# A change to a kernel

A Trainium2 kernel in raw Bass. Each change is traced through the code before it is run; then its result is given, and at the end why.

## The inputs

From the reference program:

~~~python
D_MODEL = 1024
BATCH = 1
SEQ = 1024
DEPTH = 1
CHUNK = 64
PLE_DIM = 256
EPS = 1e-6
LRU_WIDTH = D_MODEL // 2
LRU_BLOCKS = 8
LRU_BLOCK = LRU_WIDTH // LRU_BLOCKS
CONV_WIDTH = 4
LRU_C = 8.0
N_Q_HEADS = 8
N_KV_HEADS = 2
HEAD_DIM = 64
Q_GROUP = N_Q_HEADS // N_KV_HEADS
WINDOW = 128
WINDOW_CHUNKS = WINDOW // CHUNK
ATTN_WIDTH = N_Q_HEADS * HEAD_DIM
KV_WIDTH = N_KV_HEADS * HEAD_DIM
MIX_WIDTH = LRU_WIDTH + ATTN_WIDTH
IN_WIDTH = 2 * LRU_WIDTH + ATTN_WIDTH + 2 * KV_WIDTH
D_FF = 4 * D_MODEL
NEG_INF = -1e30
kernel_name = "hymba_rglru_swa_sink_alibi_block"
_drawn_inputs = setup_inputs
def setup_inputs(seed: int = 0) -> dict:
    key = jax.random.key(seed)
    ks = jax.random.split(key, 24)
    f32 = jnp.float32
    def nrm(k, shape, scale):
        return jax.random.normal(k, shape, f32) * scale
    def gain(k, shape):
        return 1.0 + 0.05 * jax.random.normal(k, shape, f32)
    a0 = jax.random.uniform(ks[10], (DEPTH, LRU_WIDTH), f32, 0.9, 0.999)
    base = a0 ** (1.0 / LRU_C)
    lam = jnp.log(base) - jnp.log1p(-base)
    return {
        "x": nrm(ks[0], (BATCH, SEQ, D_MODEL), 1.0),
        "p": nrm(ks[1], (DEPTH, BATCH, SEQ, PLE_DIM), 1.0),
        "g_mix": gain(ks[2], (DEPTH, D_MODEL)),
        "w_in": nrm(ks[3], (DEPTH, D_MODEL, IN_WIDTH), D_MODEL ** -0.5),
        "w_conv": nrm(ks[4], (DEPTH, CONV_WIDTH, LRU_WIDTH), CONV_WIDTH ** -0.5),
        "b_conv": nrm(ks[5], (DEPTH, LRU_WIDTH), 0.02),
        "w_lru_a": nrm(ks[6], (DEPTH, LRU_BLOCKS, LRU_BLOCK, LRU_BLOCK), LRU_BLOCK ** -0.5),
        "b_lru_a": nrm(ks[7], (DEPTH, LRU_WIDTH), 0.02),
        "w_lru_i": nrm(ks[8], (DEPTH, LRU_BLOCKS, LRU_BLOCK, LRU_BLOCK), LRU_BLOCK ** -0.5),
        "b_lru_i": nrm(ks[9], (DEPTH, LRU_WIDTH), 0.02),
        "lru_lambda": lam,
        "sinks": nrm(ks[11], (DEPTH, N_Q_HEADS), 0.5),
        "g_lru_out": gain(ks[12], (DEPTH, LRU_WIDTH)),
        "g_attn_out": gain(ks[13], (DEPTH, ATTN_WIDTH)),
        "w_out": nrm(ks[14], (DEPTH, MIX_WIDTH, D_MODEL), MIX_WIDTH ** -0.5),
        "g_ffn": gain(ks[15], (DEPTH, D_MODEL)),
        "w_ff1": nrm(ks[16], (DEPTH, D_MODEL, D_FF), D_MODEL ** -0.5),
        "w_ff2": nrm(ks[17], (DEPTH, D_FF, D_MODEL), D_FF ** -0.5),
        "g_ple": gain(ks[18], (DEPTH, D_MODEL)),
        "w_ple_gate": nrm(ks[19], (DEPTH, D_MODEL, D_MODEL), D_MODEL ** -0.5),
        "w_ple_proj": nrm(ks[20], (DEPTH, PLE_DIM, D_MODEL), PLE_DIM ** -0.5),
        "g_final": gain(ks[21], (D_MODEL,)),
    }
def setup_inputs(seed=0):
    import zlib
    import numpy as np
    out = dict(_drawn_inputs(seed))
    spreads = {}
    factors = {'b_lru_a': 21.369, 'b_lru_i': 8.0, 'g_ple': 25.929}
    for name, (base, spread) in spreads.items():
        noise = np.random.default_rng([zlib.crc32(name.encode()), seed]).standard_normal(out[name].shape)
        drawn = base * np.exp(spread * noise) if base else spread * noise
        out[name] = __import__('jax').numpy.asarray(drawn.astype(out[name].dtype))
    for name, factor in factors.items():
        out[name] = (out[name] * factor).astype(out[name].dtype)
    return out
~~~

## The kernel

This version passes the check below. Parts that the changes do not touch are left out, as marked.

~~~python
from contextlib import ExitStack
import numpy as np
import concourse.bass as bass
from concourse import mybir
F32 = mybir.dt.float32
F32R = mybir.dt.float32r
ALU = mybir.AluOpType
ACT = mybir.ActivationFunctionType
AX = mybir.AxisListType
P = 128
SEQ = 1024
D = 1024
# ... lines 13 to 15 left out
LT = LRU // P
ATT = D // 2
HD = 64
NQ, NKV = 8, 2
CHUNK = 64
KVW = NKV * HD
# ... lines 22 to 50 left out
FIRST_FF = ((1, 2, 0, 3), (4, 5, 1, 2))
GATE_AT = [7, 10, 13, 16]
# ... lines 53 to 83 left out
SUM_BANKS = (0, 1, 3, 2)
# ... lines 85 to 92 left out
VEC = {}
for _name, _n in (("g_mix", KD), ("w_conv", 4 * LT), ("b_conv", LT), ("b_lru_a", LT), ("b_lru_i", LT),
                  ("lru_lambda", LT), ("g_lru_out", LT), ("g_attn_out", LT), ("g_ffn", KD), ("g_ple", KD),
                  ("g_final", KD), ("sinks", 8)):
    VEC[_name] = slice(sum(v.stop - v.start for v in VEC.values()), sum(v.stop - v.start for v in VEC.values()) + _n)
NVEC = sum(v.stop - v.start for v in VEC.values())
def build(nc, x, p, vectors, gates_w, w_in, w_out, w_ff1, w_ff2, w_ple_gate, w_ple_proj, alibi, out):
    ctx = ExitStack()
    with ctx:
        KB = 1024
        base = -(-(nc.sbuf_base) // 32) * 32
        def at(name, offset, shape, dt=F32):
            return nc.alloc_sbuf_tensor_at(name, shape, dt, offset=base + offset)
        def sem(name):
            return ctx.enter_context(nc.semaphore(name))
        XT, HH, HL, WH, WL, ST = 0, 32 * KB, 64 * KB, 96 * KB, 112 * KB, 128 * KB
        T, Y, G, Q = 144 * KB, 160 * KB, 176 * KB, 192 * KB
        KV = 208 * KB
        xT = at("xT", XT, [P, KD, SEQ])
        h_hi = at("h_hi", HH, [P, KD, SEQ], F32R)
        h_lo = at("h_lo", HL, [P, KD, SEQ], F32R)
        w_hi = at("w_hi", WH, [P, 2, PIECE], F32R)
# ... lines 115 to 120 stand in the diff
        lru_i = at("lru_i", T + 4 * KB, [P, SEQ])
        lru_u = at("lru_u", T + 8 * KB, [P, SEQ])
        lane = at("lane", T + 12 * KB, [P, LT + 1, SEQ])
        gl = at("gl", G, [P, LT, SEQ])
        r_lru = at("r_lru", G + 12 * KB, [P, SEQ])
        qT = at("qT", Q, [P, SEQ // CHUNK, LT, CHUNK])
        kT = at("kT", KV, [P, PAD + SEQ])
        vT = at("vT", KV + 4 * (PAD + SEQ), [P, PAD + SEQ])
        v_first = at("v_first", T + 8 * KB, [P, SEQ // CHUNK // 2, P])
        v_second = at("v_second", Y + 12 * KB, [P, SEQ // CHUNK // 2, P])
        prob = at("prob", G, [P, 2, 1024])
        probT = at("probT", G + 8 * KB, [P, 1024])
        bias = at("bias", G + 12 * KB, [P, 512])
        r_ffn = at("r_ffn", ST + 3 * 4 * HP, [P, SEQ])
        raw = ((at("raw00", G, [P, LT, HALF]), at("raw01", T, [P, LT, HALF])),
               (at("raw10", T + 8 * KB, [P, LT, HALF]), at("raw11", Q, [P, LT, HALF])))
        usq = at("usq", KV + 4 * (PAD + SEQ), [P, 2, HALF])
        u22 = at("u22", Y + 12 * KB, [P, 2, HALF])
        w1_raw = (at("w1_raw0", WL + 8 * KB, [P, PIECE]), at("w1_raw1", WL, [P, PIECE]))
        slot_at = (WH + 8 * KB, WH + 12 * KB, ST, ST + 4 * KB, ST + 8 * KB, Y, Y + 4 * KB)
        slot_hi = [at(f"slot_hi{i}", o, [P, LT, P], F32R)[:, :, :] for i, o in enumerate(slot_at)]
        slot_lo = [at(f"slot_lo{i}", o + 2 * KB, [P, LT, P], F32R)[:, :, :] for i, o in enumerate(slot_at)]
        s2_raw = at("s2_raw", slot_at[1] + 2 * KB, [P, LT, P])[:, :, :]
        s4_raw = at("s4_raw", Y + 8 * KB, [P, LT, P])[:, :, :]
        s1_raw = at("s1_raw", Y + 10 * KB, [P, LT, P])[:, :, :]
        w2_set = at("w2_set", WH, [P, 2, D])
        late_set = [at(f"late_set{i}", HL + 8 * KB * i, [P, 2, D]) for i in range(len(LATE_SETS))]
        ring_at = (WL + 8 * KB, WL, WH + 8 * KB, WH, T, T + 8 * KB, G, G + 8 * KB, Y, Y + 8 * KB, Q, Q + 8 * KB)
        left_hi = [at(f"left_hi{i}", o, [P, HALF], F32R) for i, o in enumerate(ring_at)]
        left_lo = [at(f"left_lo{i}", o + 2 * KB, [P, HALF], F32R) for i, o in enumerate(ring_at)]
        left_raw = [at(f"left_raw{i}", o + 2 * KB, [P, HALF]) for i, o in enumerate(ring_at)]
        right_hi = [at(f"right_hi{i}", o + 4 * KB, [P, HALF], F32R) for i, o in enumerate(ring_at)]
        right_lo = [at(f"right_lo{i}", o + 6 * KB, [P, HALF], F32R) for i, o in enumerate(ring_at)]
        right_raw = [at(f"right_raw{i}", o + 6 * KB, [P, HALF]) for i, o in enumerate(ring_at)]
# ... lines 155 to 162 left out
        t_hi = {1: at("t1_hi", G + 8 * KB, [P, LT, HALF], F32R), 2: at("t2_hi", T, [P, LT, HALF], F32R),
                3: h_hi[:, 0:LT, 0:HALF], 4: at("t4_hi", Q + 8 * KB, [P, LT, HALF], F32R)}
        t_lo = {1: at("t1_lo", G, [P, LT, HALF], F32R), 2: at("t2_lo", T + 8 * KB, [P, LT, HALF], F32R),
                3: h_lo[:, 0:LT, 0:HALF], 4: at("t4_lo", Q, [P, LT, HALF], F32R)}
# ... lines 167 to 169 left out
        pT = at("pT", T + 8 * KB, [P, 2, SEQ])
        pT_hi = at("pT_hi", T, [P, 2, SEQ], F32R)
        pT_lo = at("pT_lo", T + 8 * KB, [P, 2, SEQ], F32R)
        pw_hi = at("pw_hi", G + 8 * KB, [P, PIECE], F32R)
# ... lines 174 to 176 left out
        gt = at("gt", Q, [P, 2, HALF])
        r_fin = at("r_fin", KV, [P, SEQ])
        sq2 = at("sq2", Q + 4 * KB, [P, RING, HALF])
        acc2 = at("acc2", KV + 4 * (PAD + SEQ), [P, SEQ])
        total_lo = at("total_lo", T + 4 * KB, [P, SEQ], F32R)
        lru_total_hi = at("lru_total_hi", Y + 12 * KB, [P, SEQ], F32R)
        att_total_hi = at("att_total_hi", T + 12 * KB, [P, SEQ], F32R)
# ... lines 184 to 189 left out
                            ("lam", [P, 6, LT]), ("nmax", [P, 2, 8]), ("smax", [P, 2, 8]),
                            ("esink", [P, 2, 8]), ("den", [P, 2, 8])):
            small[name] = at(name, at_byte, shape)
            if name == "r_mix":
                mix_total_hi = at("mix_total_hi", at_byte, shape, F32R)
            at_byte += -(-4 * int(np.prod(shape[1:])) // 32) * 32
        r_mix, ident, ones, vec = (small[n] for n in ("r_mix", "ident", "ones", "vec"))
        relu = at("relu", KV + 2 * 4 * (PAD + SEQ), [P, 2, HALF])
        ones_r = at("ones_r", at_byte, [P, P], F32R)
        nsink, eps, lam = (small[n] for n in ("nsink", "eps", "lam"))
        nmax, smax, esink, den = (small[n] for n in ("nmax", "smax", "esink", "den"))
        (v_mix, v_conv, v_bconv, v_ba, v_bi, v_lam, v_lru, v_att, v_ffn, v_ple, v_fin, sink) = (
            vec[:, VEC[n]] for n in VEC)
        c_tanh, c_exp = lam[:, 4, :], lam[:, 5, :]
        bank = [ctx.enter_context(nc.psum_tensor(f"bank{i}", [P, HALF], F32)) for i in range(8)]
        x_in = [sem(f"x_in{i}") for i in range(8)]
        stage_in = [sem(f"stage_in{i}") for i in range(STAGES)]
        vec_in, gatew_in, bias_in, p_in = sem("vec_in"), sem("gatew_in"), sem("bias_in"), sem("p_in")
        pw_in, pw_high, pw_ready, pp_kept = sem("pw_in"), sem("pw_high"), sem("pw_ready"), sem("pp_kept")
        last_square = sem("last_square")
        first_w_in, first_x_in, third_x_in, last_done = (
            sem(n) for n in ("first_w_in", "first_x_in", "third_x_in", "last_done"))
# ... lines 212 to 217 stand in the diff
        main_done, gates_done, ss_done, vt_done, s_done, pt_done, o_done, ff1_done, gate_done, ple_done = (
            sem(n) for n in ("main_done", "gates_done", "ss_done", "vt_done", "s_done", "pt_done", "o_done",
                             "ff1_done", "gate_done", "ple_done"))
        w_high, h_high, sq_done, rms_done, lam_exp, gates_sig, lru_tanh, lru_exp, lru_root = (
            sem(n) for n in ("w_high", "h_high", "sq_done", "rms_done", "lam_exp", "gates_sig", "lru_tanh",
                             "lru_exp", "lru_root"))
        gelu_done, vt_read, exp_done, pt0_read, pp_high, gate_sig, x_scaled = (
            sem(n) for n in ("gelu_done", "vt_read", "exp_done", "pt0_read", "pp_high", "gate_sig", "x_scaled"))
        dve_chain, lam_abs, lam_ready, h_ready, main_free, conv_done, lru_m2, state_done = (
            sem(n) for n in ("dve_chain", "lam_abs", "lam_ready", "h_ready", "main_free", "conv_done", "lru_m2",
                             "state_done"))
        y_done, y_normed, s_read, max_done, den_done, pt1_read, o_read, pads_ready = (
            sem(n) for n in ("y_done", "y_normed", "s_read", "max_done", "den_done", "pt1_read", "o_read",
                             "pads_ready"))
        att_normed, ffn_scaled, ffn_high, ffn_ready = (
            sem(n) for n in ("att_normed", "ffn_scaled", "ffn_high", "ffn_ready"))
        w1_in = (sem("w1_in0"), sem("w1_in1"))
        w1_high, w1_split, s_made, prod_done = (sem(n) for n in ("w1_high", "w1_split", "s_made", "prod_done"))
        w2_in, w2_made, w2_spilled = (sem(n) for n in ("w2_in", "w2_made", "w2_spilled"))
        late_in, late_made = sem("late_in"), sem("late_made")
        p1_read, p5_read, u2_made, c22_made, c12_made, c21_made = (
            sem(n) for n in ("p1_read", "p5_read", "u2_made", "c22_made", "c12_made", "c21_made"))
        u_scaled, u_squared, u_summed = sem("u_scaled"), sem("u_squared"), sem("u_summed")
        spilled_b22, spilled_t12, spilled_b21, spilled_b11 = (
            sem(n) for n in ("spilled_b22", "spilled_t12", "spilled_b21", "spilled_b11"))
        r_banked, t_banked, step_done = sem("r_banked"), sem("t_banked"), sem("step_done")
        ring_in = [sem(f"ring_in{i}") for i in range(8)]
        left_high, left_ready, right_high, right_ready = (
            sem(n) for n in ("left_high", "left_ready", "right_high", "right_ready"))
        t_made, t_high, t_ready = ({i: sem(f"{n}{i}") for i in (1, 2, 3, 4)} for n in ("t_made", "t_high", "t_ready"))
        fin_diagonal, fin_spread, fin_kept = (sem(n) for n in ("fin_diagonal", "fin_spread", "fin_kept"))
        y_added, pp_ready, gate_scaled, x_gated, fin_ready = (
            sem(n) for n in ("y_added", "pp_ready", "gate_scaled", "x_gated", "fin_ready"))
        def half(hf):
            return slice(hf * HALF, (hf + 1) * HALF)
# ... lines 253 to 282 left out
        def total_rest(eng, n):
            src, hi, lo = total_parts(n)
            eng.wait_ge(total_high, SPLIT_SUMS.index(n) + 1)
            eng.tensor_tensor(lo, src, hi, ALU.subtract).then_inc(total_low, 1)
# ... lines 287 to 294 left out
        def yl(j):
            return lane[:, j, :]
# ... lines 297 to 304 left out
        def main_bank(g):
            if g < L0:
                if g < 8:
                    return bank[g], None
                return bank[g % IN_BANKS], g - 8 if g < 12 else g - IN_BANKS
            if g < A0:
                i = (g - L0) % OUT_BANKS
                if g - L0 < OUT_BANKS:
                    return bank[i], max(q for q in range(L0) if q % IN_BANKS == i)
                return bank[i], g - OUT_BANKS
            if g == A0:
                return bank[6], None
            i = A_BANKS[(g - A0) % 4]
            if g == A0 + 4:
                return bank[i], max(q for q in range(L0, A0) if (q - L0) % OUT_BANKS == i)
            if g - A0 < 4:
                return bank[i], max(q for q in range(L0, A0) if (q - L0) % OUT_BANKS == i) if i < OUT_BANKS else None
            return bank[i], g - 4
        def in_group(g):
            if g < 8:
                return (g % 4) // 2, g // 4, g % 2
            return g // 4, (g % 4) // 2, g % 2
# ... lines 327 to 332 stand in the diff
            if n < 2:
                eng.wait_ge(main_done, 6 + 2 * n)
            elif n < IN_PIECES:
                eng.wait_ge(main_done, 4 * (n + 1))
            elif n < IN_PIECES + 2:
                eng.wait_ge(main_done, L0 + 8 * (n - IN_PIECES + 1))
            else:
                eng.wait_ge(main_done, A0 + 12 + 4 * (n - IN_PIECES - 2))
        def tokens(part):
            return slice(PARTS[part][0], sum(PARTS[part]))
        def span(n):
            return (half(n % 2), HALF) if n < SS_FIN else (tokens(n - SS_FIN), PARTS[n - SS_FIN][1])
        def ring_tile(ring, q):
            return ring[:, q % RING, :] if q < SQ_BY[SS_FIN] else ring[:, q % RING, 0:PARTS[LAST][1]]
        def result(k, part):
            return xT[:, k, tokens(part)]
        def cell(q):
            m, t = CELLS[q]
            first, width = GATE_TOKENS[t]
            return m, t, slice(first, first + width), width
        def scaled(k):
            return xT[:, k, tokens(LAST)]
# ... lines 355 to 378 left out
        block = ctx.enter_context(nc.Block())
        @block.sync
        def _(sp):
# ... lines 382 to 404 left out
            for n in range(2, IN_PIECES):
                load_piece(n, w_in, n)
                if n == 2:
                    sp.dma_start(gate_w[:, :, :, :], gates_w).then_inc(gatew_in, 16)
            load_piece(IN_PIECES, w_out, 0)
            sp.wait_ge(y_normed, LT)
            sp.dma_start(bias[:, :], alibi).then_inc(bias_in, 16)
# ... lines 412 to 476 left out
            def sp_block(b, u_before, w1_next, w2_out, w2_next, u_at):
                spill_b21((b[0] - 1, b[1], b[2]), u_before)
                if w1_next is not None:
                    sp.wait_ge(w1_split, at_block(b, PRODUCTS, -PRODUCTS))
                    load_w1(w1_next, b[0] % 2)
                if w2_out is not None:
                    spill_w2(b, w2_out)
                spill_b22(b, u_b22[u_at])
                if w2_out is not None:
# ... lines 486 to 554 left out
            for part in range(LAST):
                for pair in range(KD // 2):
                    k = 2 * pair
                    sp.wait_ge(out_ready[k], part + 1)
                    sp.wait_ge(out_ready[k + 1], part + 1)
                    sp.dma_start(out_tiles[:, k:k + 2, tokens(part)], result(slice(k, k + 2), part)
# ... lines 561 to 567 left out
            sp.wait_ge(last_done, 16 * (len(SP_STORES) + len(ACT_STORES)))
        @block.gpsimd
        def _(pool):
            pool.memset(ident[:, :], 0.0).then_inc(pool_chain, 1)
            pool.memset(ones[:, :], 1.0).then_inc(consts, 1)
            pool.memset(eps[:, :], EPS).then_inc(consts, 1)
            pool.wait_ge(pool_chain, 1)
            pool.affine_select(out=ident[:, :], in_=ident[:, :], compare_op=ALU.not_equal, fill=1.0,
                               base=0, pattern=[[-1, P]], channel_multiplier=1).then_inc(consts, 1)
            def low(s):
                n, h = place(s)
                pool.wait_ge(w_high, s + 1)
                o = h * HP
                lo, hi = w_lo[:, slot(n), o:o + HP], w_hi[:, slot(n), o:o + HP]
                pool.tensor_tensor(lo, stage[:, s % STAGES, :], hi, ALU.subtract).then_inc(w_split, 1)
            def sums(n, ring, total):
                for i in range(SQ_TILES[n]):
                    add_square(pool, n, i, ring, total)
            def probs(u):
                pool.wait_ge(den_done, u + 1)
                e = prob[:, u % 2, :].rearrange("p (b k) -> p b k", k=P)
                pool.tensor_tensor(e, e, den[:, u % 2, :].unsqueeze(2).to_broadcast([P, 8, P]),
# ... lines 590 to 595 stand in the diff
                total_rest(pool, n)
            pool.wait_ge(w_split, 2 * 7)
            low(2 * 7)
            low(2 * 7 + 1)
            for u in range(UNITS):
                if u == 3:
                    low(2 * 8)
                    low(2 * 8 + 1)
                probs(u)
                if u == 6:
                    low(2 * 9)
                    low(2 * 9 + 1)
                if u == UNITS - 3:
                    total_rest(pool, SS_ATT)
            low(2 * 10)
            low(2 * 10 + 1)
            sums(SS_FFN, sq, acc)
            total_rest(pool, SS_FFN)
            def w1_prepare(b, e, use):
                raw = w1_raw[e]
                a11, a21, a12, a22 = (w1_quarter(raw, q) for q in range(4))
                def low(i):
                    pool.wait_ge(w1_high, at_block(b, PRODUCTS, i + 1 - 2 * PRODUCTS))
                    pool.tensor_tensor(slot_lo[i], w1_left(raw, i), slot_hi[i], ALU.subtract).then_inc(w1_split, 1)
# ... lines 620 to 624 left out
                pool.tensor_tensor(a21, a11, a21, ALU.subtract).then_inc(s_made, 1)
# ... lines 626 to 628 left out
                pool.tensor_tensor(s2_raw, s1_raw, a11, ALU.subtract).then_inc(s_made, 1)
                pool.wait_ge(s_made, at_block(b, 4, -5))
                pool.tensor_tensor(s4_raw, a12, s2_raw, ALU.subtract).then_inc(s_made, 1)
# ... lines 632 to 642 left out
            for s in range(STEPS):
                o = ring_slot(s)
                pool.wait_ge(left_high, s + 1)
                pool.tensor_tensor(left_lo[o][:, :], left_raw[o][:, :], left_hi[o][:, :], ALU.subtract
# ... lines 647 to 677 left out
        @block.tensor
        def _(pe):
            def passes(o, whi, wlo, hh, hl, first, last, onto=False):
                pe.matmul(o, whi, hh, start=first, stop=False, skip_group_check=onto)
                pe.matmul(o, whi, hl, start=False, stop=False, skip_group_check=onto)
                return pe.matmul(o, wlo, hh, start=False, stop=last, skip_group_check=onto)
            def group(g, n, kt, m, hf, k_h, h_first, ready, middle=None):
# ... lines 685 to 687 left out
                if before is not None:
                    pe.wait_ge(main_free, before + 1)
                for k in range(kt):
# ... lines 691 to 694 left out
                    if h_first is not None:
                        pe.wait_ge(h_ready, h_first + k + 1)
                    if middle is not None and k == kt // 2:
# ... lines 698 to 701 left out
                    last = passes(o, sl[0], sl[1], hh, hl, k == 0, k == kt - 1)
                last.then_inc(main_done, 1)
            def first_half():
# ... lines 705 to 717 left out
                for s in range(4):
# ... lines 719 to 721 left out
                    for k in range(4 * h + (s == 0), 4 * h + 4):
                        if s == 0 and k == 2:
                            pe.wait_ge(w_split, 1)
                        if n == 0:
                            pe.wait_ge(h_ready, H_MIX + k + 1)
                        for m in range(2):
                            c = k * 256 + m * P
                            last = passes(bank[2 * n + m][:, :], w_hi[:, n, c:c + P], w_lo[:, n, c:c + P],
                                          h_hi[:, k, half(0)], h_lo[:, k, half(0)], k == 0, k == KD - 1)
                            if k == KD - 1:
                                last.then_inc(main_done, 1)
            def sum_rows(n, total, b):
                if n >= 1:
                    pe.wait_ge(rms_done, n)
                tok, width = span(n)
                if n in SPLIT_SUMS:
                    _, hi, lo = total_parts(n)
                    pe.wait_ge(ones_ready, 1)
                    pe.wait_ge(total_low, SPLIT_SUMS.index(n) + 1)
                    pe.matmul(bank[b][:, 0:width], ones_r[:, :], hi, start=True, stop=False)
                    pe.matmul(bank[b][:, 0:width], ones_r[:, :], lo, start=False, stop=True).then_inc(ss_done, 1)
                else:
                    pe.wait_ge(sq_used, SQ_BY[n])
# ... lines 745 to 764 stand in the diff
                if i >= 2:
                    pe.wait_ge(vt_read, i - 1)
                else:
                    pe.wait_ge(gates_sig, 16)
                for c in range(4 * i, 4 * i + 4):
                    last = pe.transpose(bank[6 + i % 2][:, (c % 4) * P:(c % 4 + 1) * P],
                                        vT[:, c * CHUNK:c * CHUNK + P], ident[:, :])
                last.then_inc(vt_done, 1)
            def scores(u):
                pe.wait_ge(main_free, IN_GROUPS - (0 if u >= UNITS // 2 else 2))
                if u >= 1:
                    pe.wait_ge(s_read, 2 * u)
                else:
                    pe.wait_ge(rms_done, SS_LRU + 2)
                for cp in range(2):
                    c = 2 * u + cp
                    for a in range(2):
                        for g in range(NKV):
                            r = slice(g * HD, (g + 1) * HD)
                            last = pe.matmul(bank[4 + g][:, (2 * cp + a) * P:(2 * cp + a + 1) * P],
                                             qT[r, c, 2 * a:2 * a + 2, :].rearrange("p a q -> p (a q)"),
                                             kT[r, c * CHUNK:c * CHUNK + P], start=True, stop=True)
                            if cp == 1 and a == 1:
                                last.then_inc(s_done, 1)
            def turn_p(u):
                pe.wait_ge(p_ready, u + 1)
                for g in range(NKV):
# ... lines 792 to 795 left out
                    for i in range(4):
                        last = pe.transpose(bank[6 + g][:, i * P:(i + 1) * P],
                                            prob[:, u % 2, (4 * g + i) * P:(4 * g + i + 1) * P], ident[:, :])
                    last.then_inc(pt_done, 1)
            def values(u):
# ... lines 801 to 808 left out
                for cp in range(2):
                    v, c = v_win(2 * u + cp)
                    for g in range(NKV):
                        last = pe.matmul(value_bank(u)[g * HD:(g + 1) * HD, cp * 256:(cp + 1) * 256],
                                         v[:, c, g * HD:(g + 1) * HD],
                                         probT[:, g * 512 + cp * 256:g * 512 + (cp + 1) * 256],
                                         start=True, stop=True)
                last.then_inc(o_done, 1)
# ... lines 817 to 821 left out
            for g in range(4, IN_GROUPS):
# ... lines 823 to 828 left out
                if g - 1 in GATE_AT:
                    middle = lambda: gates(GATE_AT.index(g - 1))
# ... lines 831 to 865 left out
            def product(b, i):
# ... lines 867 to 875 left out
                for k in range(LT):
                    last = passes(o, slot_hi[i][:, k, :], slot_lo[i][:, k, :], hh[:, k, :], hl[:, k, :],
                                  i < 4 and k == 0, k == LT - 1, i >= 4)
                last.then_inc(prod_done, 1)
            pe.wait_ge(rms_done, SS_ATT + 2)
            for b in range(PLAIN):
                pe.wait_ge(w_split, 2 * (FF_FIRST + b + 1))
                for hf in range(2):
# ... lines 884 to 887 left out
                    for k, m in [(k, m) for k in range(KD) for m in range(2)]:
# ... lines 889 to 892 left out
                        last = passes(bank[FIRST_FF[b][2 * hf + m]][:, :], w_hi[:, n, c:c + P], w_lo[:, n, c:c + P],
                                      h_hi[:, k, half(hf)], h_lo[:, k, half(hf)], k == 0, k == KD - 1)
                        if k == KD - 1:
                            last.then_inc(ff1_done, 1)
# ... lines 897 to 913 left out
            for s in range(STEPS):
# ... lines 915 to 922 left out
                for m in range(LT):
# ... lines 924 to 926 left out
                    last = passes(bank[4 * (i % 2) + SUM_BANKS[m]][:, :], left_hi[o][:, m * P:(m + 1) * P],
                                  left_lo[o][:, m * P:(m + 1) * P], right_hi[o][:, :], right_lo[o][:, :], n == 0,
                                  n == FF_BLOCKS - 1)
                last.then_inc(step_done, 1)
            pe.wait_ge(y_added, ADDS_BY[5])
            sum_rows(SS_PLE, acc2, 7)
            def gate(q, middle=None):
# ... lines 934 to 940 left out
                for i, k in enumerate(PLE_ORDER[t > 0]):
# ... lines 942 to 945 left out
                    if middle is not None and i == 1:
                        middle()
                    c = k * 256 + (m % 2) * P
                    last = passes(o, w_hi[:, slot(n), c:c + P], w_lo[:, slot(n), c:c + P],
                                  h_hi[:, k, tok], h_lo[:, k, tok], i == 0, i == KD - 1)
                last.then_inc(gate_done, 1)
            def project(j, m, tok, width):
# ... lines 953 to 966 left out
                for k in range(2):
                    c = k * D + m * P
                    last = passes(o[:, 0:width], pw_hi[:, c:c + P], pw_lo[:, c:c + P],
                                  pT_hi[:, k, tok], pT_lo[:, k, tok], k == 0, k == 1)
                last.then_inc(ple_done, 1)
# ... lines 972 to 990 left out
            def column_sums(c, src, first, last):
                return pe.matmul(bank[FIN_BANKS[c]][:, 0:1], src[:, c * P:(c + 1) * P], ones[:, 0:1], start=first, stop=last)
# ... lines 993 to 1007 left out
        @block.scalar
        def _(act):
            def high(s):
# ... lines 1011 to 1014 left out
                act.activation(hi, stage[:, s % STAGES, :], ACT.Copy).then_inc(w_high, 1)
            def stage_count(s):
                return 16 * (s // STAGES + 1)
            def split_high(i, src, scale, k, hf):
# ... lines 1019 to 1021 left out
                if scale is None:
                    act.activation(dst, src, ACT.Copy).then_inc(h_high, 1)
                else:
                    act.activation(dst, src, ACT.Copy, scale=scale).then_inc(h_high, 1)
# ... lines 1026 to 1032 left out
            def total_head(n):
                src, hi, _ = total_parts(n)
                act.wait_ge(sq_used, SQ_BY[n])
                act.activation(hi, src, ACT.Copy).then_inc(total_high, 1)
            def root(n, b, dst, width):
                act.wait_ge(ss_done, n + 1)
                tok, cols = span(n)
                act.activation(dst[:, tok], bank[b][:, 0:cols], ACT.Sqrt, bias=eps[:, 0:1],
# ... lines 1041 to 1046 left out
            act.activation(w_hi[:, 0, 0:QP], stage[:, 0, 0:QP], ACT.Copy).then_inc(first_high, 1)
# ... lines 1048 to 1059 left out
            act.activation(w_hi[:, 0, QP:HP], stage[:, 0, QP:HP], ACT.Copy).then_inc(w_high, 1)
            mix_high(2, 0)
            mix_square(0, 0)
            mix_high(3, 0)
            high(1)
            for k in range(1, 4):
                mix_square(k, 0)
            mix_high(4, 0)
            high(2)
            mix_high(5, 0)
            mix_square(4, 0)
            mix_high(6, 0)
            mix_square(5, 0)
            mix_high(7, 0)
            high(3)
            mix_square(6, 0)
            mix_square(7, 0)
            for k in range(KD):
                mix_high(k, 1)
                mix_square(k, 1)
                if k == 1:
                    act.activation(ones_r[:, :], ones[:, :], ACT.Copy).then_inc(ones_ready, 1)
                    total_head(SS_MIX)
            root(SS_MIX, 7, r_mix, D)
            total_head(SS_MIX + 1)
# ... lines 1085 to 1115 stand in the diff
                    j = GATE_AT.index(g - 1)
                    act.wait_ge(lru_m2, j + 1)
                    act.activation(lru_u[:, :], lru_u[:, :], ACT.Sqrt).then_inc(lru_root, 1)
                if g in (14, 17):
                    for j in (2 * (g == 17), 2 * (g == 17) + 1):
                        act.wait_ge(main_free, 12 if g == 14 else 16)
                        act.activation(gl[:, j, :], gl[:, j, :], ACT.Gelu_apprx_tanh).then_inc(gelu_done, 1)
                if g in (20, 21):
                    hf = g - 20
                    act.wait_ge(state_done, LT)
                    for j in range(LT):
                        act.wait_ge(y_done, j + 1)
                        square(SQ_BY[SS_LRU + hf] - 4 + j, sq, yl(j)[:, half(hf)])
                if g == 22:
                    total_head(SS_LRU)
                    total_head(SS_LRU + 1)
                if g in (23, 24):
                    root(SS_LRU + g - 23, 5, r_lru, LRU)
                if 22 <= g < 26:
                    i = g - 22
                    act.wait_ge(vt_done, i + 1)
                    act.wait_ge(state_done, LT)
                    v, c = v_win(4 * i)
                    act.activation(v[:, c:c + 4, :], bank[6 + i % 2][:, :].rearrange("p (c d) -> p c d", d=P), ACT.Copy
                                   ).then_inc(vt_read, 1)
            def exps(u):
                act.wait_ge(max_done, u + 1)
                for i in range(8):
                    e = prob[:, u % 2, i * P:(i + 1) * P]
                    act.activation(e, e, ACT.Exp, bias=nmax[:, u % 2, i:i + 1],
                                   accum_out=den[:, u % 2, i:i + 1]).then_inc(exp_done, 1)
                act.activation(esink[:, u % 2, :], smax[:, u % 2, :], ACT.Exp).then_inc(exp_done, 1)
            def lru_high(hf):
                act.wait_ge(main_done, IN_GROUPS - 2 + 2 * hf)
                for j in range(LT):
                    act.wait_ge(y_normed, 4 * hf + j + 1)
                    split_high(H_LRU + 4 * hf + j, yl(j)[:, half(hf)], None, j, hf)
# ... lines 1153 to 1159 left out
            for u in range(UNITS):
# ... lines 1161 to 1163 left out
                act.activation(probT[:, 0:512], bank[6][:, :], ACT.Copy).then_inc(pt0_read, 1)
                if u == 0:
                    lru_high(1)
                if u == UNITS - 1:
                    act.wait_ge(pt_done, 2 * UNITS)
                    act.activation(probT[:, 512:1024], bank[7][:, :], ACT.Copy).then_inc(pt1_read, 1)
# ... lines 1170 to 1195 left out
            def ffn_split(k, hf):
# ... lines 1197 to 1199 left out
                act.activation(h_hi[:, k, half(hf)], xT[:, k, half(hf)], ACT.Copy, scale=v_ffn[:, k:k + 1]
                               ).then_inc(ffn_high, 1)
            def ffn_scale(k, hf):
# ... lines 1203 to 1205 left out
                act.activation(raw_h(k, hf), xT[:, k, half(hf)], ACT.Copy, scale=v_ffn[:, k:k + 1]
# ... lines 1207 to 1269 left out
            def t_high_part(i, tiles=range(LT)):
                for k in tiles:
# ... lines 1272 to 1276 left out
                    act.activation(t_hi[i][:, k, :], t_raw[i][:, k, :], ACT.Copy).then_inc(t_high[i], 1)
# ... lines 1278 to 1285 left out
                    act.activation(bank[T_BANKS[n % 2]][:, :], t_hi[i][:, k, :], ACT.Copy).then_inc(t_banked, 1)
            def w1_high_part(b, e, use, i):
# ... lines 1288 to 1293 left out
                act.activation(slot_hi[i], w1_left(w1_raw[e], i), ACT.Copy).then_inc(w1_high, 1)
            def embedding_high(i):
                if i < 4:
                    act.wait_ge(p_in, 16)
                    act.activation(pT_hi[:, i % 2, half(i // 2)], pT[:, i % 2, half(i // 2)], ACT.Copy
                                   ).then_inc(pp_high, 1)
                else:
                    act.wait_ge(pw_in, 32)
                    o = slice((i - 4) * HP, (i - 3) * HP)
                    act.activation(pw_hi[:, o], pw_raw[:, o], ACT.Copy).then_inc(pw_high, 1)
            def first_bank(b):
                act.wait_ge(prod_done, at_block(b, PRODUCTS, 1 - 2 * PRODUCTS))
                act.wait_ge(u_scaled, at_block(b, 4, 0))
                act.activation(late[:, 1, :], bank[0][:, :], ACT.Copy).then_inc(p1_read, 1)
# ... lines 1308 to 1320 left out
            def step_high(s):
                o = ring_slot(s)
                act.wait_ge(ring_in[RING_SEM[o]], 32 * RING_COUNT[s])
                act.activation(left_hi[o][:, :], left_raw[o][:, :], ACT.Copy).then_inc(left_high, 1)
                act.activation(right_hi[o][:, :], right_raw[o][:, :], ACT.Copy).then_inc(right_high, 1)
# ... lines 1326 to 1337 left out
            for hf in range(2):
                act.activation(bank[4 + hf][:, :], r_ffn[:, half(hf)], ACT.Copy).then_inc(r_banked, 1)
# ... lines 1340 to 1365 left out
            def keep(m):
                act.wait_ge(ple_done, m + 1)
                act.activation(kept[:, m, :], bank[4 + m % 4][:, :], ACT.Copy).then_inc(pp_kept, 1)
# ... lines 1369 to 1395 left out
            def sigmoid(q):
                act.wait_ge(gate_scaled, q + 1)
                g = gt[:, q % 2, 0:cell(q)[3]]
                act.activation(g, g, ACT.Sigmoid).then_inc(gate_sig, 1)
# ... lines 1400 to 1404 left out
            def final_scale(k):
# ... lines 1406 to 1410 left out
                act.activation(scaled(k), x_k, ACT.Copy, scale=v_fin[:, k:k + 1]).then_inc(x_scaled, 1)
# ... lines 1412 to 1431 left out
            for c in range(LAST_HALVES):
                act.wait_ge(ss_done, SS_FIN + LAST + c + 1)
                act.activation(fin_column(c), bank[FIN_BANKS[c]][:, 0:1], ACT.Sqrt, bias=eps[:, 0:1], scale=1.0 / D
# ... lines 1435 to 1438 left out
            act.activation(r_fin[:, tokens(LAST)], bank[7][:, 0:PARTS[LAST][1]], ACT.Copy).then_inc(fin_kept, 1)
# ... lines 1440 to 1444 left out
        @block.vector
        def _(dve):
# ... lines 1447 to 1451 left out
            def split_low(i, src, scale, k, hf):
# ... lines 1453 to 1456 left out
                if scale is None:
                    dve.tensor_tensor(o, src, hi, ALU.subtract).then_inc(h_ready, 1)
                else:
                    dve.scalar_tensor_tensor(out=o, in0=src, scalar=scale, in1=hi, op0=ALU.mult,
                                             op1=ALU.subtract).then_inc(h_ready, 1)
            def w_low(s):
# ... lines 1463 to 1466 left out
                dve.tensor_tensor(w_lo[:, slot(n), o:o + HP], stage[:, s % STAGES, :], w_hi[:, slot(n), o:o + HP],
                                  ALU.subtract).then_inc(w_split, 1)
# ... lines 1469 to 1503 left out
            def conv(j):
                dve.wait_ge(main_free, 5 + j if j < 2 else 8)
                if j >= 1:
                    dve.wait_ge(conv_done, j)
                o, x_j = yl(j), lx(j)
                link(dve.tensor_scalar(o, x_j, v_conv[:, 12 + j:13 + j], v_bconv[:, j:j + 1], ALU.mult, ALU.add))
                for s in (1, 2, 3):
# ... lines 1511 to 1515 left out
                    else:
                        ins.then_inc(conv_done, 1)
            def decays(j):
# ... lines 1519 to 1525 left out
                dve.wait_ge(conv_done, j + 1)
                dve.wait_ge(gates_done, 4 * j + 4)
                link(dve.tensor_tensor(yl(j), lru_i[:, :], yl(j), ALU.mult))
            def states(j):
                dve.wait_ge(lru_root, j + 1)
                link(dve.tensor_tensor(yl(j), yl(j), lru_u[:, :], ALU.mult))
                dve.tensor_tensor_scan(yl(j), lru_r[:, :], yl(j), 0.0, ALU.mult, ALU.add).then_inc(state_done, 1)
# ... lines 1533 to 1538 left out
            dve.tensor_tensor(w_lo[:, 0, 0:QP], stage[:, 0, 0:QP], w_hi[:, 0, 0:QP], ALU.subtract
# ... lines 1540 to 1545 left out
            dve.tensor_tensor(w_lo[:, 0, QP:HP], stage[:, 0, QP:HP], w_hi[:, 0, QP:HP], ALU.subtract
# ... lines 1547 to 1582 left out
            def multiply_y(j):
                dve.wait_ge(gelu_done, j + 1)
                dve.wait_ge(state_done, j + 1)
                dve.tensor_tensor(yl(j), yl(j), gl[:, j, :], ALU.mult).then_inc(y_done, 1)
            def norm_y(hf):
                for j in range(LT):
                    dve.wait_ge(sq_done, SQ_BY[SS_LRU + hf] - 3 + j)
                    dve.scalar_tensor_tensor(out=yl(j)[:, half(hf)], in0=yl(j)[:, half(hf)],
                                             scalar=v_lru[:, j:j + 1], in1=r_lru[:, half(hf)],
                                             op0=ALU.mult, op1=ALU.mult).then_inc(y_normed, 1)
            def low_y(hf):
                for j in range(LT):
                    dve.wait_ge(y_normed, 4 * hf + j + 1)
                    split_low(H_LRU + 4 * hf + j, yl(j)[:, half(hf)], None, j, hf)
            def softmax_front(u):
# ... lines 1598 to 1600 left out
                for g in range(NKV):
                    dve.wait_ge(s_done, 2 * u + g + 1)
                    dve.scalar_tensor_tensor(
                        out=s[:, g * 512:(g + 1) * 512].rearrange("p (c k) -> p c k", c=2),
                        in0=bank[4 + g][:, :].rearrange("p (c k) -> p c k", c=2), scalar=HD ** -0.5,
                        in1=bias[:, g * 256:(g + 1) * 256].unsqueeze(1).to_broadcast([P, 2, 256]),
# ... lines 1607 to 1632 left out
            for g in range(8, IN_GROUPS - 2):
                evac(g)
                if g - 1 in GATE_AT:
                    decays(GATE_AT.index(g - 1))
                if g - 2 in GATE_AT:
                    states(GATE_AT.index(g - 2))
# ... lines 1639 to 1642 left out
                if g + 1 in GATE_AT and g + 1 < GATE_AT[-1]:
                    conv(GATE_AT.index(g + 1) + 1)
# ... lines 1645 to 1720 left out
            def ffn_low(k, hf):
                dve.wait_ge(ffn_high, KD * hf + k + 1)
                dve.scalar_tensor_tensor(out=h_lo[:, k, half(hf)], in0=xT[:, k, half(hf)], scalar=v_ffn[:, k:k + 1],
                                         in1=h_hi[:, k, half(hf)], op0=ALU.mult, op1=ALU.subtract
# ... lines 1725 to 1759 left out
            def sum_t3(b):
                dve.wait_ge(u_squared, at_block(b, 4, 2))
                dve.wait_ge(u_squared, at_block(b, 4, 1))
                dve.tensor_tensor(u22[:, 1, :], u22[:, 0, :], bank[6][:, :], ALU.subtract).then_inc(u_summed, 1)
            def sum_t1(b):
                dve.wait_ge(u_squared, at_block(b, 4, 3))
                dve.tensor_tensor(usq[:, 0, :], bank[6][:, :], late[:, 0, :], ALU.subtract).then_inc(u_summed, 1)
# ... lines 1767 to 1769 left out
            def sum_t4(b):
                dve.wait_ge(u_squared, at_block(b, 4, 4))
                dve.wait_ge(u_summed, at_block(b, 4, 3))
                dve.tensor_tensor(relu[:, 1, :], bank[6][:, :], usq[:, 1, :], ALU.subtract).then_inc(u_summed, 1)
            def t_make(i, k):
                n11, n12, n21, n22 = (raw[0][1][:, k, :], raw[0][0][:, k, :], raw[1][1][:, k, :], raw[1][0][:, k, :])
                if i == 3:
                    dve.wait_ge(ffn_scaled, LT + k + 1)
                    ins = dve.tensor_tensor(t_raw[3][:, k, :], n22, n12, ALU.subtract)
                elif i == 1:
                    dve.wait_ge(ffn_ready, k + 1)
                    dve.wait_ge(ffn_scaled, KD + k + 1)
                    ins = dve.tensor_tensor(t_raw[1][:, k, :], n12, n11, ALU.subtract)
                elif i == 2:
                    dve.wait_ge(ffn_ready, LT + k + 1)
                    dve.wait_ge(t_made[1], k + 1)
                    ins = dve.tensor_tensor(t_raw[2][:, k, :], n22, t_raw[1][:, k, :], ALU.subtract)
                else:
                    dve.wait_ge(ffn_ready, KD + LT + k + 1)
                    dve.wait_ge(t_made[2], k + 1)
                    ins = dve.tensor_tensor(t_raw[4][:, k, :], n21, t_raw[2][:, k, :], ALU.subtract)
                ins.then_inc(t_made[i], 1)
            def t_low(i, k):
# ... lines 1793 to 1797 left out
                dve.tensor_tensor(t_lo[i][:, k, :], t_raw[i][:, k, :], hi, ALU.subtract).then_inc(t_ready[i], 1)
# ... lines 1799 to 1801 left out
            def w2_sum(w, i, made):
                a11, a21, a12, a22 = (w2_quarter(w, 0, 0), w2_quarter(w, 1, 0), w2_quarter(w, 0, 1),
                                      w2_quarter(w, 1, 1))
                out, one, other, op = ((a22, a21, a22, ALU.add), (a21, a11, a21, ALU.subtract),
                                       (a11, a22, a11, ALU.subtract), (a12, a12, a11, ALU.subtract))[i]
                dve.tensor_tensor(out, one, other, op).then_inc(made, 1)
            def hidden(b, sums=True, last=False):
# ... lines 1809 to 1843 left out
                if last:
# ... lines 1845 to 1854 left out
                if not last:
# ... lines 1856 to 1860 left out
                if last:
# ... lines 1862 to 1867 left out
            def right_low(s):
                o = ring_slot(s)
                dve.wait_ge(right_high, s + 1)
                dve.tensor_tensor(right_lo[o][:, :], right_raw[o][:, :], right_hi[o][:, :], ALU.subtract
# ... lines 1872 to 1880 left out
            def embedding_low(i):
                if i < 4:
                    k, hf = i % 2, i // 2
                    dve.wait_ge(pp_high, i + 1)
                    dve.tensor_tensor(pT_lo[:, k, half(hf)], pT[:, k, half(hf)], pT_hi[:, k, half(hf)],
                                      ALU.subtract).then_inc(pp_ready, 1)
                else:
                    o = slice((i - 4) * HP, (i - 3) * HP)
                    dve.wait_ge(pw_high, i - 3)
                    dve.tensor_tensor(pw_lo[:, o], pw_raw[:, o], pw_hi[:, o], ALU.subtract).then_inc(pw_ready, 1)
# ... lines 1891 to 1976 left out
            def out_tile(k, part):
                dve.scalar_tensor_tensor(out=result(k, part), in0=xT[:, k, tokens(part)], scalar=v_fin[:, k:k + 1],
                                         in1=r_fin[:, tokens(part)], op0=ALU.mult, op1=ALU.mult
# ... lines 1980 to 2031 left out
def kernel(**inputs):
# ... lines 2033 to 2040 left out
    heads = np.arange(ATT).reshape(NKV, NQ // NKV, HD).transpose(1, 0, 2).ravel()
# ... lines 2042 to 2046 left out
    for i, n in enumerate(("w_lru_a", "w_lru_i")):
        for j in range(LT):
            for b in range(2):
                gates_w[b * HD:(b + 1) * HD, i, j, b * HD:(b + 1) * HD] = f[n][0, 2 * j + b]
    sinks = f["sinks"][0].reshape(NKV, 1, 2, 2).repeat(2, axis=1).transpose(3, 0, 1, 2).reshape(2, 1, 8).repeat(
        HD, axis=1).reshape(P, 8)
# ... lines 2053 to 2067 left out
    head = (4 * np.arange(2)[None, :, None] + 2 * np.arange(2)[None, None, :]
            + np.repeat(np.arange(2), HD)[:, None, None])
# ... lines 2070 to 2079 left out
~~~

## The check

Each version is built for the chip and then run in the instruction-level simulator with its race detector on. The run must end, and the outputs must be finite and agree with the reference within bounds. A version can fail by a data race, a semaphore race, a deadlock, NaN or inf, wrong values, a read of memory that it has not written, or a refusal by the build. The simulator fills memory that was never written with NaN and refuses most reads of bytes that still belong to an earlier tile. The race detector takes semaphore waits and drains, with what follows from them, as order. Queue order serves between TensorE's matmuls and transposes, except in the row-tile case below; on another engine it does not order a compute instruction's write after an earlier compute instruction's read, whatever the distance. It also counts as data races, when nothing orders them, two engines on one PSUM bank and 32-partition quadrant, reads included; two matmuls from different row tiles of one tiling mode into one bank and quadrant; and two Pool instructions in which different Q7 cores both read or both write the same 16 partitions, the cores being counted from each operand's start partition. A wait on an engine's compute instruction covers its earlier compute instructions. Most reads of SBUF or PSUM bytes last written under another tensor's name are refused, padding included.

## Change 1, to the kernel above

~~~diff
--- before.py
+++ after.py
@@ -115,6 +115,10 @@
         w_lo = at("w_lo", WL, [P, 2, PIECE], F32R)
         stage = at("stage", ST, [P, STAGES, HP])
         gate_w = at("gate_w", Q, [P, 2, LT, P])
+        gate_hi = at("gate_hi", Q + 4 * KB, [P, LT, 2 * HD], F32R)
+        gate_lo = at("gate_lo", Q + 6 * KB, [P, LT, 2 * HD], F32R)
+        y_hi = at("y_hi", Q + 8 * KB, [P, SEQ], F32R)
+        y_lo = at("y_lo", Q + 12 * KB, [P, SEQ], F32R)
         sq = at("sq", T, [P, RING, HALF])
         acc = at("acc", T + 4 * KB, [P, SEQ])
         lru_r = at("lru_r", T, [P, SEQ])
@@ -212,6 +216,8 @@
         first_high, first_low = sem("first_high"), sem("first_low")
         out_ready = [sem(f"out_ready{k}") for k in range(KD)]
         out_done = [sem(f"out_done{pair}") for pair in range(KD // 2)]
+        gatew_high, gatew_low = sem("gatew_high"), sem("gatew_low")
+        conv_high, conv_low = sem("conv_high"), sem("conv_low")
         ones_ready, total_high, total_low = sem("ones_ready"), sem("total_high"), sem("total_low")
         consts, w_split, sq_used, p_ready, pool_chain = (
             sem(n) for n in ("consts", "w_split", "sq_used", "p_ready", "pool_chain"))
@@ -327,6 +333,11 @@
         def gate_block(i, n):
             m = n ^ i
             return slice(m * HD, (m + 1) * HD)
+        def gate_pair(part, n):
+            return part[gate_block(0, n), :, :].rearrange("p j (i c) -> p j i c", i=2)
+        def gate_source(n):
+            block = gate_block(0, n)
+            return gate_w[block, :, :, block].rearrange("p i j c -> p j i c")
         def place(s):
             return (s % 2, s // 2) if s < 4 else (s // 2, s % 2)
         def piece_free(eng, n):
@@ -590,6 +601,18 @@
                                    ALU.mult).then_inc(p_ready, 1)
             for n in (SS_MIX, SS_MIX + 1):
                 total_rest(pool, n)
+            for n in range(2):
+                pool.wait_ge(gatew_high, n + 1)
+                if n >= 1:
+                    pool.wait_ge(gatew_low, n)
+                pool.tensor_tensor(gate_pair(gate_lo, n), gate_source(n), gate_pair(gate_hi, n), ALU.subtract
+                                   ).then_inc(gatew_low, 1)
+            pool.wait_ge(gatew_low, 2)
+            for j in range(LT):
+                pool.wait_ge(conv_high, j + 1)
+                if j >= 1:
+                    pool.wait_ge(gates_done, 4 * j)
+                pool.tensor_tensor(y_lo[:, :], yl(j), y_hi[:, :], ALU.subtract).then_inc(conv_low, 1)
             sums(SS_LRU, sq, acc)
             sums(SS_LRU + 1, sq, acc)
             for n in (SS_LRU, SS_LRU + 1):
@@ -745,20 +768,23 @@
                     pe.matmul(bank[b][:, 0:width], ones[:, :], total[:, tok], start=True, stop=True
                               ).then_inc(ss_done, 1)
             def gates(j):
-                pe.wait_ge(gatew_in, 16)
-                pe.wait_ge(conv_done, j + 1)
+                pe.wait_ge(gatew_low, 2)
+                pe.wait_ge(conv_low, j + 1)
                 for hf in range(2):
                     for i in range(2):
                         if j >= 1:
                             pe.wait_ge(gates_sig, 4 * (j - 1) + 2 * hf + i + 1)
                         else:
                             pe.wait_ge(main_free, 8)
-                    for i in range(2):
+                    for w_part, y_part, at_end in ((gate_hi, y_hi, False), (gate_hi, y_lo, False),
+                                                   (gate_lo, y_hi, True)):
                         for n in range(2):
                             block = gate_block(0, n)
-                            last = pe.matmul(bank[4 + 2 * hf + i][gate_block(i, n), :], gate_w[block, i, j, block],
-                                             yl(j)[block, half(hf)], start=True, stop=True)
-                        last.then_inc(gates_done, 1)
+                            last = pe.matmul(bank[4 + 2 * hf + n][:, :], w_part[block, j, :],
+                                             y_part[block, half(hf)], start=w_part is gate_hi and y_part is y_hi,
+                                             stop=at_end)
+                            if at_end:
+                                last.then_inc(gates_done, 1)
             def turn_v(i):
                 pe.wait_ge(main_free, 4 * 4 + 4)
                 pe.wait_ge(pads_ready, 2)
@@ -1085,31 +1111,39 @@
             root(SS_MIX + 1, 7, r_mix, D)
             act.wait_ge(lam_abs, 1)
             act.activation(lam[:, 1, :], lam[:, 0, :], ACT.Exp, scale=-1.0).then_inc(lam_exp, 1)
+            act.wait_ge(gatew_in, 16)
+            for n in range(2):
+                act.activation(gate_pair(gate_hi, n), gate_source(n), ACT.Copy).then_inc(gatew_high, 1)
+            def conv_split(j):
+                act.wait_ge(conv_done, j + 1)
+                if j >= 1:
+                    act.wait_ge(gates_done, 4 * j)
+                act.activation(y_hi[:, :], yl(j), ACT.Copy).then_inc(conv_high, 1)
             def lru_gates(j):
                 if j >= 1:
                     act.wait_ge(state_done, j)
                 for hf in range(2):
                     for i, (dst, bv) in enumerate(((lru_r, v_ba), (lru_i, v_bi))):
-                        act.wait_ge(gates_done, 4 * j + 2 * hf + i + 1)
-                        if i == 0:
-                            act.activation(dst[:, half(hf)], bank[4 + 2 * hf][:, :], ACT.Sigmoid,
-                                           bias=bv[:, j:j + 1]).then_inc(gates_sig, 1)
-                        else:
-                            act.activation(dst[gate_block(0, 0), half(hf)], bank[5 + 2 * hf][gate_block(1, 0), :],
-                                           ACT.Sigmoid, bias=bv[gate_block(0, 0), j:j + 1])
-                            act.activation(dst[gate_block(0, 1), half(hf)], bank[5 + 2 * hf][gate_block(1, 1), :],
-                                           ACT.Sigmoid, bias=bv[gate_block(0, 1), j:j + 1]).then_inc(gates_sig, 1)
+                        act.wait_ge(gates_done, 4 * j + 2 * hf + 2)
+                        act.activation(dst[gate_block(0, 0), half(hf)], bank[4 + 2 * hf][gate_block(0, i), :],
+                                       ACT.Sigmoid, bias=bv[gate_block(0, 0), j:j + 1])
+                        act.activation(dst[gate_block(0, 1), half(hf)], bank[5 + 2 * hf][gate_block(0, i), :],
+                                       ACT.Sigmoid, bias=bv[gate_block(0, 1), j:j + 1]).then_inc(gates_sig, 1)
                 act.wait_ge(lam_ready, 1)
                 act.wait_ge(gates_sig, 4 * j + 4)
                 act.activation(lru_u[:, :], lru_r[:, :], ACT.Tanh, scale=c_tanh[:, j:j + 1]).then_inc(lru_tanh, 1)
                 act.wait_ge(lru_tanh, j + 1)
                 act.activation(lru_r[:, :], lru_r[:, :], ACT.Exp, scale=c_exp[:, j:j + 1]).then_inc(lru_exp, 1)
+                if j + 1 < LT:
+                    conv_split(j + 1)
             for g in range(IN_GROUPS):
                 if g % 4 == 0 and g >= 4:
                     n = g // 4 + 1
                     piece_free(act, n - 2)
                     high(2 * n)
                     high(2 * n + 1)
+                if g == GATE_AT[0]:
+                    conv_split(0)
                 if g in GATE_AT:
                     lru_gates(GATE_AT.index(g))
                 if g - 1 in GATE_AT:
~~~

### Trace

1. The diff, hunk by hunk.
 - Hunk 1 adds `gate_hi` (Q+4 KB, 2 KB), `gate_lo` (Q+6 KB, 2 KB), `y_hi` (Q+8 KB, 4 KB) and `y_lo` (Q+12 KB, 4 KB), all F32R.
 - Hunk 2 adds semaphores `gatew_high`, `gatew_low`, `conv_high`, `conv_low`.
 - Hunk 3 adds views `gate_pair` and `gate_source`.
 - Hunk 4 makes Pool write `gate_lo` (two instructions) and `y_lo` (four).
 - Hunk 5 makes `gates` three F32R passes into banks 4 to 7, one bank per (hf, n), 128 output rows each.
 - Hunk 6 makes ACT write `gate_hi` and `y_hi`, and redirects the sigmoid reads.

2. Space. `gate_w` is 2·4·128·4 = 4 KB at Q. The new tensors fill Q+4 to Q+16 KB, exactly the 16 KB of `qT`, below KV. The printed early tensors sit in XT, HH, WH, ST, T, Y and G. The other printed users of Q (`raw11`, `t4_*`, `gt`, `sq2`, ring) belong to later phases. Some allocation lines are left out.

3. Can `qT` overwrite a live gate operand? Gelu at `g == 17` waits `main_free` 16 and `turn_v` waits `main_free` 20, so groups 8-15 are the gelu branch, 16-19 are k and v, and 20-27 are q. A `qT` write follows main group 20 or later. `gates(3)` is issued in group 17 (`g - 1 in GATE_AT`), earlier on PE. A wait on `main_done` 21 covers it. `gates(3)` itself waited for `conv_low` 4 and `gatew_low` 2, which stand after every Pool and ACT access of these bytes. This closes.

4. Views. `gate_source(n)` is [64, 2, 4, 64] turned to [64, 4, 2, 64]; `gate_pair` is the same shape with row j holding (i c). The source strides are j 128, i 512, c 1: three free dimensions, which the three 3-D patterns of a tensor_tensor hold. The host fills `gates_w` block-diagonally, so block n holds both gates' weights of LRU block 2j+n.

5. Matmul shapes. Stationary `w_part[block, j, :]` is [64, 128]; moving is [64, 512]; output [128, 512], one full bank. Both are F32R, and both operands start at partition 64n. The first pass has `start` true (`gate_hi`, `y_hi`); the next two have it false; the third has `stop`. Each n owns bank 4+2hf+n, so `first_mm` of one group cannot clear the bits of the other; the Trainium skill's PSUM page limits clearing to the bank of the output.

6. Row tiles. n = 0 uses rows 0-63 and n = 1 rows 64-127. Is one bank ever written from both? Banks 4 and 6 only from n = 0, banks 5 and 7 only from n = 1, for every j. Earlier full-array use is behind `main_free` 8. For j = 1, hf = 1 the waits are `gates_sig` 3 and 4, and both sigmoids of that hf read both banks; waiting for the second covers both. No conflict.

7. Sigmoid reads. Rows 64i of bank 4+2hf+n are gate i of channel block n. ACT reads `bank[4 + 2 * hf][gate_block(0, i)]` into `dst[gate_block(0, 0)]`, and bank 5+2hf into block 1; the bias follows the destination channel. So i = 0 goes to `lru_r`, i = 1 to `lru_i`. `gates_done` now rises once per n: after hf = 0 it is 4j+2, after hf = 1 it is 4j+4. The wait `4 * j + 2 * hf + 2` matches, and `decays` still waits 4j+4. `gates_sig` still rises four times per j, on the second instruction, which covers the first.

8. Split of y, j = 0: ACT waits `conv_done` 1, writes `y_hi`, `conv_high` 1; Pool writes `y_lo`, `conv_low` 1; PE reads. j = 1: ACT waits `conv_done` 2 and `gates_done` 4, so PE's reads are over, and Pool's read of `y_hi` preceded `conv_low` 1, which PE awaited. Pool waits `gates_done` 4 before rewriting `y_lo`. j = 3: `gates_done` 12 likewise. `decays(j)` rewrites `yl(j)` after `gates_done` 4j+4, behind ACT's and Pool's reads through the same chain. `conv(j+1)` writes `yl(j+1)`, another lane.

9. Pool cores. The n = 1 instruction starts at partition 64, so its core 0 works on 64-79, where a full-height instruction uses core 4. Is anything unordered next to it? Before it stands `pool.wait_ge(gatew_low, 1)`, which covers the n = 0 instruction and the earlier `total_rest`. After it stands `pool.wait_ge(gatew_low, 2)`, before the first full-height `y_lo`. The GPSIMD page of the Trainium skill asks for a completion wait exactly there. The n = 0 instruction uses cores 0-3 on partitions 0-63, as full-height work does.

10. Removed wait: PE no longer waits `gatew_in`. ACT waits it before writing `gate_hi`; Pool reads `gate_w` after `gatew_high`; PE waits `gatew_low` 2, which follows all of that.

11. Could ACT block for ever? `gatew_in` is awaited before group loop trips 0-3, which do nothing on ACT; trip 4 needs piece 2, queued just ahead of the gate DMA. That load depends on early stage splits, whose ACT halves are already issued. `conv_split(0)` at trip 7 needs `conv(0)`, gated by `main_free` 5. `conv_split(1)` ends `lru_gates(0)`: the loop starts at 8 and yields only `conv(2)` at DVE trip 9 and `conv(3)` at trip 12, so `conv(0)` and `conv(1)` stand ahead of it, in left-out lines. `conv_split(2)` at ACT trip 10 needs DVE trip 9, whose `states(0)` needs `lru_root` 1 from ACT trip 8. `conv_split(3)` at trip 13 needs DVE trip 12, after `states(1)` at trip 12, fed by ACT trip 11. Each dependency points backward. Pool stays in the loop until ACT trip 13; its next work, `sums(SS_LRU)`, needs trip 20. No cycle shows.

12. Numerics. hi·hi + hi·lo + lo·hi is the form `passes` uses throughout; the dropped lo·lo term is tiny.

13. Forecast. The riskiest new access is the rewriting of `y_hi` and `y_lo` for j ≥ 1, closed by `wait_ge(gates_done, 4 * j)` on both writers; next is the Pool half-height instruction, closed by the two `gatew_low` waits. The remaining doubt lies in left-out DVE order and allocations. A pass is expected.

Verdict before the run: it passes the check (chance of passing: 85 in 100).

### Result

The version passed the check. It also gave the right result on a Trainium2 chip.

## Why change 1 passed

A near version failed with a data race:

~~~text
RaceCondition: Serialization hazard (Pool instruction with Q7 core 0 reading SBUF partitions 64-79 then Pool instruction with Q7 core 4 reading SBUF partitions 64-79): the earlier instruction is Pool instruction #13 and engine Pool is only synchronized with Pool instructions through #11 when the current instruction issues; two Q7 cores both reading, or both writing, the same 16 SBUF partitions at the same time can corrupt data and hang the Pool engine (seen on trn2 hardware). Make the Pool engine wait for the earlier instruction's completion before it issues the current one.
Earlier instruction:
[cut]
~~~

From that version to this one:

~~~diff
--- before.py
+++ after.py
@@ -604,6 +604,9 @@
             for n in range(2):
                 pool.wait_ge(gatew_high, n + 1)
+                if n >= 1:
+                    pool.wait_ge(gatew_low, n)
                 pool.tensor_tensor(gate_pair(gate_lo, n), gate_source(n), gate_pair(gate_hi, n), ALU.subtract
                                    ).then_inc(gatew_low, 1)
+            pool.wait_ge(gatew_low, 2)
             for j in range(LT):
                 pool.wait_ge(conv_high, j + 1)
~~~

The easiest place to break was Pool's change of operand height. `gate_lo` is built by two half-height instructions, and the second starts at partition 64. With cores counted from the operand's start, its core 0 takes partitions 64-79. The next compute instruction, the first full-height `y_lo` subtraction, gives 64-79 to core 4. Both read there.

The line that keeps them apart is `pool.wait_ge(gatew_low, 2)`, met only when the second half-height instruction completes. `conv_high` cannot stand in for it: ACT's `conv_split(0)` waits on `conv_done`, and nothing on that path waits for `gatew_low`.

The near version lacked this wait, and the message reports core 0 reading 64-79 and then core 4 reading 64-79 with no completion wait. It names the instructions only by number, but of Pool's instructions up to there only the n = 1 subtraction starts at partition 64, and the first `y_lo` is the next compute instruction after it. The other added wait, on `gatew_low` 1, also orders the second half-height instruction behind the first; whether it is needed alone was not run.

The deciding rule comes from the message: two Q7 cores may not both read, or both write, the same 16 partitions unless Pool waits for the earlier completion. The message says the hazard was seen on trn2 hardware; this version gave the right result on a chip.

The trace in hindsight. Step 9 decided it: it counted the cores from partition 64, named the full-height neighbour, and closed the pair with `pool.wait_ge(gatew_low, 2)`.

Its attribution is false: "asks for a completion wait exactly there". The GPSIMD page asks for a wait when a Pool instruction reads partitions that another core wrote. The first `y_lo` reads `yl(0)` and `y_hi`, which Pool did not write; the read-read rule stands in the check's list and in the message.

Step 2's list of regions is incomplete: `h_lo` sits in HL, `w_lo` in WL, and `kT` and `vT` in KV; none of them lies in Q, so its conclusion stands. Step 3's placing of the groups, step 11's early `conv(0)` and `conv(1)`, and step 2's allocations rested partly on left-out lines. The passing run settles for the simulator that no deadlock, overwrite or refusal follows from them.

To carry over. When a change puts a Pool instruction that starts at a non-zero partition next to a full-height one, recount the Q7 cores from each operand's start and look for a wait on the earlier one's completion, even if both only read.
